# A change to a kernel

A Trainium2 kernel in Tile. Each change is traced through the code before it is run; then its result is given, and at the end why.

## The inputs

From the reference program:

~~~python
D_MODEL = 2048
BATCH = 1
SEQ = 256
DEPTH = 1
BRANCH_W = D_MODEL // 2
N_BRANCH = 4
NORM_EPS = 1e-6
HGRN_EXPAND = 128
HGRN_HEADS = BRANCH_W // HGRN_EXPAND
HGRN_CHUNK = 64
S5_GROUP = 16
S5_GROUPS = BRANCH_W // S5_GROUP
S5_STATE = 64
S5_DT_MIN = 1e-3
S5_DT_MAX = 1e-1
S5_MAX_RE = -1e-4
RWKV_HEAD = 64
RWKV_HEADS = BRANCH_W // RWKV_HEAD
RWKV_DECAY_LORA = 64
RWKV_A_LORA = 64
RWKV_SHIFT_W = 3 * BRANCH_W + RWKV_DECAY_LORA + RWKV_A_LORA
RWKV_DECAY_SCALE = 0.606531
RWKV_LN_EPS = 64e-5
M2_HEADDIM = 64
M2_HEADS = BRANCH_W // M2_HEADDIM
M2_GROUPS = 4
M2_STATE = 128
M2_CONV = 4
M2_CHUNK = 128
M2_CONV_CH = BRANCH_W + 2 * M2_GROUPS * M2_STATE
M2_NORM_EPS = 1e-5
IN_SPLITS = (BRANCH_W, BRANCH_W, BRANCH_W, BRANCH_W,
             BRANCH_W, BRANCH_W,
             RWKV_SHIFT_W, BRANCH_W,
             M2_CONV_CH, M2_HEADS, BRANCH_W,
             N_BRANCH * D_MODEL)
W_IN = sum(IN_SPLITS)
kernel_name = 'hybrid_hgrn2_s5_rwkv7_ssd_gated_block'
~~~

The reference program's inputs, by name, type and shape:

~~~text
x: float32 [1, 256, 2048]
norm_pre: float32 [1, 2048]
norm_post: float32 [1, 2048]
w_in: float32 [1, 2048, 21648]
gate_bias: float32 [1, 4, 2048]
w_up: float32 [1, 4, 1024, 2048]
w_out: float32 [1, 2048, 2048]
hgrn_lb_logits: float32 [1, 1024]
hgrn_norm: float32 [1, 1024]
s5_a_re: float32 [1, 64, 64]
s5_a_im: float32 [1, 64, 64]
s5_log_dt: float32 [1, 64]
s5_b_re: float32 [1, 64, 64, 16]
s5_b_im: float32 [1, 64, 64, 16]
s5_c_re: float32 [1, 64, 16, 64]
s5_c_im: float32 [1, 64, 16, 64]
s5_d: float32 [1, 1024]
s5_w_glu: float32 [1, 1024, 1024]
s5_b_glu: float32 [1, 1024]
rwkv_mu: float32 [1, 3200]
rwkv_w0: float32 [1, 1024]
rwkv_w2: float32 [1, 64, 1024]
rwkv_a0: float32 [1, 1024]
rwkv_a2: float32 [1, 64, 1024]
rwkv_k_k: float32 [1, 1024]
rwkv_k_a: float32 [1, 1024]
rwkv_r_k: float32 [1, 1024]
rwkv_ln_w: float32 [1, 1024]
rwkv_ln_b: float32 [1, 1024]
m2_conv_w: float32 [1, 4, 2048]
m2_conv_b: float32 [1, 2048]
m2_dt_bias: float32 [1, 16]
m2_a_log: float32 [1, 16]
m2_d: float32 [1, 16]
m2_norm: float32 [1, 1024]
~~~

## The kernel

This version passes the check below. Parts that the changes do not touch are left out, as marked.

~~~python
import math
import sys
from collections import deque
from contextlib import ExitStack
import concourse.bass as bass
import concourse.tile as tile
from concourse import mybir
from concourse._compat import with_exitstack
from concourse.masks import make_identity
F32 = mybir.dt.float32
F32R = mybir.dt.float32r
I8 = mybir.dt.int8
BF16 = mybir.dt.bfloat16
AF = mybir.ActivationFunctionType
ALU = mybir.AluOpType
AX = mybir.AxisListType
PSUM = bass.MemoryType.PSUM
DRAM = bass.MemoryType.DRAM
D = 2048
W = 1024
KT = D // 128
NI = W // 128
DECAY = 0.606531
MAGIC = 12582912.0
TWO_PI_DOWN = 6.2831850051879883
HALF_PI = 1.5707963267948966
NEG_BIG = -3.0e38
C_QA, C_FA, C_IA, C_ZA = 0, 1024, 2048, 3072
C_UB, C_ZB = 4096, 5120
C_R, C_K, C_V, C_WD = 6144, 7168, 8192, 9216
C_ZC = 9344
C_XBC, C_DT, C_ZD = 10368, 12416, 12432
C_G = 13456
PAR = {}
_PAR_ROWS = []
# ... lines 36 to 45 left out
NPAR = 384
NSLOT = 37
SLOT = 1024
RAW_BUFS = 3
LAG = 1
BANKS = 4
BLOCKED = -1
LATENCY = 0.12
PE_GAP = 0.0
DMA_RATE = 220e3
HL_BUFS = 4
AHEAD = 3.7
SLACK = 1.0
_TABLES = {"exp": (AF.Exp, AF.Tanh), "ln": (AF.Ln,), "sigmoid": (AF.Sigmoid, AF.Tanh), "sqrt": (AF.Sqrt,),
           "silu": (AF.Silu, AF.Sin, AF.Tanh), "gelu": (AF.Gelu_apprx_tanh, AF.Tanh)}
_TABLE = {AF.Exp: "exp", AF.Ln: "ln", AF.Sigmoid: "sigmoid", AF.Tanh: "exp", AF.Silu: "silu", AF.Sqrt: "sqrt",
          AF.Sin: "silu", AF.Gelu_apprx_tanh: "gelu"}
class _Kern:
    def __init__(self, ctx, tc, drams):
# ... lines 65 to 67 left out
        self.const = ctx.enter_context(tc.tile_pool(name="const", bufs=1))
        self.wpool = ctx.enter_context(tc.tile_pool(name="wpool", bufs=3))
        self.slots = ctx.enter_context(tc.tile_pool(name="slots", bufs=NSLOT))
        self.small = ctx.enter_context(tc.tile_pool(name="small", bufs=1))
        self.dr = ctx.enter_context(tc.tile_pool(name="dr", bufs=1, space=DRAM))
        self.psg = ctx.enter_context(tc.tile_pool(name="psg", bufs=2, space=PSUM))
        self.psb = ctx.enter_context(tc.tile_pool(name="psb", bufs=BANKS, space=PSUM))
# ... lines 75 to 83 left out
        self.last = None
# ... lines 85 to 87 left out
    def big(self, shape, dtype=F32, name="t"):
        self.n += 1
        n = 1
        for x in shape[1:]:
            n *= x
        assert n <= SLOT
        t = self.slots.tile(shape, dtype, tag="slot", name=f"{name}_{self.n}")
        self.tiles.append(t)
        return t
    @staticmethod
    def live(tiles):
        for i in range(len(tiles) - 1, -1, -1):
            if sys.getrefcount(tiles[i]) <= 2:
                del tiles[i]
        return len(tiles)
    def room(self, n):
        return self.live(self.tiles) + n <= NSLOT
    def wait(self, n):
        for _ in range(100):
            if self.room(n):
                return
            yield BLOCKED
    def wait_banks(self, n):
        for _ in range(100):
            if self.live(self.banks) + n <= BANKS:
                return
            yield BLOCKED
    def fm(self, name, n=2):
        return [self.big([128, 4, 256], name=f"{name}{j}") for j in range(n)]
    def sm(self, shape, tag, dtype=F32, bufs=1):
        self.n += 1
        return self.small.tile(shape, dtype, tag=tag, name=f"{tag}_{self.n}", bufs=bufs)
    def bank(self, shape=None):
        self.n += 1
        t = self.psb.tile(shape or [128, 512], F32, tag="pb", name=f"pb_{self.n}")
        self.banks.append(t)
        return t
    def dram(self, shape, name):
        return self.dr.tile(shape, F32, tag=name, name=name)
    @staticmethod
    def _n(ap):
        n = 1
        for x in ap.shape[1:]:
            n *= x
        return n
# ... lines 133 to 162 left out
    def act(self, out, in_, func, **kw):
        t = _TABLE.get(func)
        cost = 0.06 + self._n(out) * 0.87e-3 + (0.09 if "accum_out" in kw else 0.0)
        if t is not None and func not in _TABLES.get(self.table, ()):
            if func == AF.Sin:
                self.nc.scalar.preload_act_table_set("silu_and_others")
            self.table = t
            self.t_act += 1.3
        ins = [in_] + [x for x in (kw.get("scale"), kw.get("bias")) if hasattr(x, "tensor")]
        self.book("t_act", cost, out, ins)
        if "accum_out" in kw:
            self.done_at[kw["accum_out"].tensor.name] = "t_act", self.t_act
        return self.nc.scalar.activation(out=out, in_=in_, func=func, **kw)
    def _dve(self, out, ins, ns):
        self.book("t_dve", 0.06 + ns * 1e-3, out, ins)
        self.last = out.tensor
    def tt(self, out, in0, in1, op):
        self._dve(out, (in0, in1), self._n(out) * 1.045)
        return self.nc.vector.tensor_tensor(out=out, in0=in0, in1=in1, op=op)
    def mul(self, out, in0, in1):
        return self.tt(out, in0, in1, ALU.mult)
    def add(self, out, in0, in1):
        return self.tt(out, in0, in1, ALU.add)
    def sub(self, out, in0, in1):
        return self.tt(out, in0, in1, ALU.subtract)
    def stt(self, out, in0, scalar, in1, op0, op1, **kw):
        self._dve(out, (in0, in1), self._n(out) * 1.045)
        return self.nc.vector.scalar_tensor_tensor(out=out, in0=in0, scalar=scalar, in1=in1, op0=op0, op1=op1, **kw)
    def ts(self, out, in0, s1, s2, op0, op1=None):
        self._dve(out, (in0,), self._n(out) * 0.53)
        if op1 is None:
            return self.nc.vector.tensor_scalar(out=out, in0=in0, scalar1=s1, scalar2=None, op0=op0)
        return self.nc.vector.tensor_scalar(out=out, in0=in0, scalar1=s1, scalar2=s2, op0=op0, op1=op1)
    def recip(self, out, in_):
        self._dve(out, (in_,), self._n(out) * 6.4)
        return self.nc.vector.reciprocal(out=out, in_=in_)
    def scan(self, out, data0, data1):
        self._dve(out, (data1,), self._n(out) * 2.09)
        return self.nc.vector.tensor_tensor_scan(out=out, data0=data0, data1=data1, initial=0.0,
                                                 op0=ALU.mult, op1=ALU.add)
    def rsum(self, out, in_, axis=AX.X):
        self._dve(out, (in_,), self._n(in_) * 1.045)
        return self.nc.vector.tensor_reduce(out=out, in_=in_, op=ALU.add, axis=axis)
    def pick(self, out, mask, data):
        self._dve(out, (), self._n(out) * 1.045)
        return self.nc.vector.copy_predicated(out, mask, data)
    def mm(self, out, lhsT, rhs, start=True, stop=True, **kw):
        n = self._n(rhs)
        if rhs.dtype == F32R:
            cost = n * 0.427e-3 if n >= 256 else n * 1.67e-3
        else:
            cost = max(n * 1.67e-3 * min(out.shape[0], 128) / 128, 0.027)
        self.book("t_pe", cost + PE_GAP * (1 if rhs.dtype == F32R else 2), out, (lhsT, rhs))
        return self.nc.tensor.matmul(out, lhsT, rhs, start=start, stop=stop, **kw)
    def tr(self, out, in_, b=0):
        p = in_.shape[0]
        self.book("t_pe", 0.109, out, (in_,))
        return self.nc.tensor.transpose(out, in_, self.ident[b:b + p, b:b + p])
    def zero(self, out):
        self.book("t_sw", 0.06 + self._n(out) * 0.83e-3, out, ())
        return self.nc.gpsimd.memset(out, 0.0)
    def select(self, ap, **kw):
        self.book("t_sw", 0.07 + self._n(ap) * 1.05e-3, ap, (ap,))
        return self.nc.gpsimd.affine_select(out=ap, in_=ap, **kw)
    def ld(self, out, in_):
        self.book_dma("t_sw", 1.2, out, in_)
        return self.nc.gpsimd.dma_start(out=out, in_=in_)
    def ldx(self, out, in_):
        if self.soft:
            return self.ld(out, in_)
        self.book_dma("t_sp", 0.5, out, in_)
        return self.nc.sync.dma_start(out=out, in_=in_)
    def st(self, out, in_):
        self.book_dma("t_act", 0.06, out, in_)
        return self.nc.scalar.dma_start(out=out, in_=in_)
    def par(self, name, i):
        o = PAR[name][0]
        return self.pt[:, o + i:o + i + 1]
    def parv(self, name):
        o, r = PAR[name]
        return self.pt[:, o:o + r]
    def split(self, hi, lo, src):
        self.act(hi, src, AF.Copy)
        self.sub(lo, src, hi.bitcast(F32))
    def rstd(self, out, ss, n, eps):
        self.ts(out, ss, 1.0 / n, eps, ALU.mult, ALU.add)
        self.act(out, out, AF.Sqrt)
        self.recip(out, out)
def setup_consts(K):
# ... lines 252 to 254 left out
    K.pt = c.tile([128, NPAR], F32, name="pt")
# ... lines 256 to 271 left out
    K.ones = c.tile([128, 1], F32, name="ones")
    nc.gpsimd.memset(K.ones, 1.0)
    K.halfpi = c.tile([128, 1], F32, name="halfpi")
    nc.gpsimd.memset(K.halfpi, HALF_PI)
    K.ind = c.tile([128, 2, 32], F32, name="ind")
# ... lines 277 to 280 left out
    K.m64 = c.tile([128, 512], BF16, name="m64")
    nc.gpsimd.memset(K.m64, 1.0)
    nc.gpsimd.memset(K.m64[:, 0:512:64], 0.0)
    K.m256 = c.tile([128, 512], BF16, name="m256")
    nc.gpsimd.memset(K.m256, 1.0)
    nc.gpsimd.memset(K.m256[:, 0:512:256], 0.0)
    K.causal = c.tile([128, 128], F32, name="causal")
# ... lines 288 to 290 left out
    K.lmask = c.tile([128, 7, 64], I8, name="lmask")
# ... lines 292 to 303 left out
    K.omu = c.tile([128, 25], F32, name="omu")
# ... lines 305 to 309 left out
    ps = K.bank()
# ... lines 311 to 314 left out
def head_sum(K, ps, i, sq):
    q, g = i % 4, i // 4
    K.mm(ps[32 * q:32 * q + 32, 0:256], K.ind[:, g, :], sq[g][:, q, :], start=(g == 0), stop=(g == 1))
def bcast_heads(K, dst, src):
    for g in range(2):
        for e in range(2):
            K.ld(dst[g][64 * e:64 * e + 64], src[:, 2 * g + e, :].unsqueeze(0).to_broadcast([64, 4, 256]))
def rwkv_branch(K, rw):
# ... lines 323 to 362 left out
        K.act(P[g], cs[g], AF.Exp, scale=-DECAY)
        yield 0
        K.act(Pi[g], cs[g], AF.Exp, scale=DECAY)
        yield 0
    yield from K.wait_banks(1)
    ps = K.bank()
# ... lines 369 to 402 left out
    ps = K.bank()
# ... lines 404 to 445 left out
    for key in ("r", "k", "wda"):
# ... lines 447 to 453 left out
        GB.append(K.big([128, 8, 2, 64], name=f"GB{c}"))
        bkT.append(K.big([128, 16, 64], name=f"bkT{c}") if c < 3 else None)
# ... lines 456 to 500 left out
    XA = K.big([128, 32, 32], name="XA")
    X = K.big([128, 32, 32], name="XT")
    tmp = K.big([128, 1024], name="invtmp")
# ... lines 504 to 520 left out
    TT = [K.big([128, 16, 64], name=f"TT{q}") for q in range(2)]
# ... lines 522 to 541 left out
        ps = [K.bank([128, 8, 32]) for _ in range(2)]
# ... lines 543 to 561 left out
        ps = K.bank([128, 16, 32])
# ... lines 563 to 574 left out
    Y = [None, None]
# ... lines 576 to 592 left out
    def put_v(q, pps):
        for g in range(2):
            for o in range(2):
                for e in range(2):
                    vb = 64 * (1 - e)
                    for dup in range(2):
                        K.act(Ws[2 * q + o][e][vb:vb + 64, 4 * g:4 * g + 4, dup, :],
                              pps[g][64 * o:64 * o + 64, :, e, :], AF.Copy)
                    yield 0
# ... lines 602 to 680 left out
        st = K.sm([128, 2, 16], "lnst")
# ... lines 682 to 731 left out
    K.lb = t
def hgrn_half(K, g, load):
# ... lines 734 to 744 left out
    K.act(T1, T1, AF.Exp, scale=-1.0)
    yield 0
    K.act(T1, T1, AF.Ln, bias=K.ones)
# ... lines 748 to 759 left out
    K.act(T2, T2, AF.Exp, scale=-1.0)
    yield 0
    K.act(T2, T2, AF.Ln, bias=K.ones)
# ... lines 763 to 775 left out
    K.act(k, f, AF.Sigmoid, scale=-1.0)
# ... lines 777 to 783 left out
    K.act(q, q, AF.Copy, scale=128.0 ** -0.5)
# ... lines 785 to 795 left out
    E, X, PS = {0: None}, {0: (k2, q2)}, {}
    def decay(h):
        e = K.big([128, 1024], name="E")
        ev, cv = rows(e, h), rows(c2, h)
        K.sub(ev, cv, cv[:, :, h - 1:h].to_broadcast([128, 512 // h, 2 * h]))
        E[h] = e
    def exps(h):
        ev = rows(E[h], h)
        K.act(ev[:, :, h:], ev[:, :, h:], AF.Exp)
        K.act(ev[:, :, :h], ev[:, :, :h], AF.Exp, scale=-1.0)
    def scale(h):
        e = E.pop(h)
        ev = rows(e, h)
        K.mul(ev[:, :, h:], ev[:, :, h:], rows(q2, h)[:, :, h:])
        K.mul(ev[:, :, :h], ev[:, :, :h], rows(k2, h)[:, :, :h])
        X[h] = (e, e)
# ... lines 812 to 828 left out
    def take(n, h):
        ps = PS.pop(h)
        if h < 64:
            K.pick(accd, K.lmask[:, n:n + 1, :].to_broadcast([128, 8, 64]), ps)
        elif h == 64:
            K.act(acc[0:64, :, 64:128], ps[0:64], AF.Copy)
        else:
            K.act(soff, ps, AF.Copy)
# ... lines 837 to 862 left out
        ps = K.bank([128, 4, 128])
# ... lines 864 to 888 left out
def tail_tm(K, o, j, norm, ohl):
    f = K.big([128, 4, 256], name="tf")
    for i2 in range(2):
        yield from K.wait_banks(1)
        ps = K.bank([128, 2, 256])
# ... lines 894 to 904 left out
        K.sub(t[:, :, 256:512], f[:, 2 * i2:2 * i2 + 2, :], t[:, :, 0:256].bitcast(F32))
def mamba_steps(K, dtr):
    nc = K.nc
    d = K.d
    hp = K.sm([16, 4], "hp")
    K.ldx(hp[:, 0:1], d["m2_dt_bias"].rearrange("o h -> h o"))
    K.ldx(hp[:, 1:2], d["m2_a_log"].rearrange("o h -> h o"))
    K.dbc = K.sm([128, 16], "dbc")
    K.ldx(K.dbc, d["m2_d"].to_broadcast([128, 16]))
    wa = K.big([16, 4, 256], name="mrow")
    wb = K.big([16, 4, 256], name="mrow")
    xx, e, z, z2 = [wa[:, j] for j in range(4)]
    dt, acs, m128, ex = [wb[:, j] for j in range(4)]
    nc.gpsimd.memset(m128, 1.0)
    nc.gpsimd.memset(m128[:, 0:256:128], 0.0)
    yield 1
    K.act(hp[:, 2:3], hp[:, 1:2], AF.Exp)
    K.act(xx, dtr, AF.Identity, bias=hp[:, 0:1])
    K.act(e, xx, AF.Abs)
    K.act(e, e, AF.Exp, scale=-1.0)
    yield 1
    K.ts(hp[:, 2:3], hp[:, 2:3], -1.0, None, ALU.mult)
    K.ts(z2, e, 2.0, None, ALU.add)
    K.recip(z2, z2)
    yield 0
    K.mul(z, e, z2)
    K.mul(z2, z, z)
    yield 0
    K.ts(dt, z2, 1.0 / 17, 1.0 / 15, ALU.mult, ALU.add)
    K.mul(dt, dt, z2)
    for n in (13, 11, 9, 7, 5, 3):
        K.stt(dt, dt, 1.0 / n, z2, ALU.add, ALU.mult)
        if n == 9:
            yield 0
    yield 0
    K.stt(dt, dt, 1.0, z, ALU.add, ALU.mult)
    K.ts(xx, xx, 0.0, None, ALU.max)
    K.stt(dt, dt, 2.0, xx, ALU.mult, ALU.add)
    yield 0
    K.ts(e, dt, hp[:, 2:3], None, ALU.mult)
    K.scan(acs, m128, e)
    K.dacs = K.dram([16, 256], "dacs")
    K.ld(K.dacs, acs)
    te, ea = ex[:, 0:128], ex[:, 128:256]
    yield 1
    K.act(te, acs[:, 0:128], AF.Exp, scale=-1.0, bias=acs[:, 127:128])
    K.act(ea, acs[:, 128:256], AF.Exp)
    yield 1
    tm = K.sm([128, 6, 16], "mtm")
    yield from K.wait_banks(1)
    ps = K.bank([128, 32, 16])
    for n, ap in enumerate((dt[:, 0:128], dt[:, 128:256], acs[:, 0:128], acs[:, 128:256], te, ea)):
        K.tr(ps[:, n, :], ap)
    yield 1
    K.act(tm, ps[:, 0:6, :], AF.Copy)
    K.mtm = tm
def mamba_half(K, g, load):
# ... lines 962 to 970 left out
        dk.append(K.big([128, 8, 128], name=f"dk{ci}"))
        K.ldx(dk[ci], K.dacs[hs, 128 * ci:128 * ci + 128].unsqueeze(0).to_broadcast([128, 8, 128]))
    yield from K.wait_banks(2)
    ps = K.bank([128, 2, 2, 128])
# ... lines 975 to 988 left out
        ps = K.bank([128, 8, 64])
        pps.append(ps)
        pf = ps.rearrange("p h k -> p (h k)")
# ... lines 992 to 1012 left out
    xe, st = xst[:, 0], xst[:, 1]
# ... lines 1014 to 1020 left out
    ps = K.bank([128, 8, 64])
# ... lines 1022 to 1030 left out
        ps = K.bank([128, 8, 64])
# ... lines 1032 to 1041 left out
    ps = K.bank([128, 8, 64])
# ... lines 1043 to 1049 left out
    yield 0
def mamba_tail(K, j, zs):
    o = K.o["d", j].rearrange("p b h k -> p b (h k)")
    ss = K.sm([128, 2, 2], "mss", bufs=2)
# ... lines 1054 to 1083 left out
    K.nc.vector.tensor_copy(out=ti, in_=k)
# ... lines 1085 to 1091 left out
    lre, dt, dre, dim_, mag, phi, den, cr, ci, t0, t1, t2, kk, em = [p[:, j] for j in range(14)]
    K.ts(lre, are, -1e-4, None, ALU.min)
    ld = K.sm([2, 32], "s5ld")
# ... lines 1095 to 1109 left out
    ps = K.bank()
# ... lines 1111 to 1146 left out
    K.act(t1, phi, AF.Sin, scale=TWO_PI_DOWN)
    K.act(t2, phi, AF.Sin, scale=math.pi)
# ... lines 1149 to 1168 left out
    K.s5 = {"phi": phi, "mag": mag}
# ... lines 1170 to 1184 left out
        hi = K.big([128, 8, 128], F32R, name="bh")
        lo = K.big([128, 8, 128], F32R, name="bl")
# ... lines 1187 to 1241 left out
def s5_load(K, i, du, duhl):
    us = K.big([128, 4, 256], F32R, name="us")
    bs = K.big([128, 2, 4, 128], F32R, name="bs")
    for p in range(2):
        K.ld(us[64 * p:64 * p + 64], duhl[i].rearrange("j p r t -> (p r) j t"))
        K.ld(bs[64 * p:64 * p + 64].rearrange("r m j c -> r (m j) c"),
             K.s5["B"][i, :, :, p:p + 2].rearrange("m j p r c -> (p r) (m j) c"))
    cu = K.big([128, 4, 256], name="cu")
    ld = K.ldx if i else K.ld
    ld(cu[:, 0:2].rearrange("p a b -> p (a b)")[:, 0:384].rearrange("p (n c) -> p n c", c=128), K.s5["C"][i])
    K.ldx(cu[:, 2], du[:, i, :])
    K.s5[i] = us, bs, cu
def split_g(K, i, g):
    if i % 2 == 0:
        K.o["ghl"][i // 2] = K.big([128, 2, 512], F32R, name="ghl")
    t = K.o["ghl"][i // 2]
    K.act(t[:, i % 2, 0:256], g, AF.Copy)
    yield 1
    K.sub(t[:, i % 2, 256:512], g, t[:, i % 2, 0:256].bitcast(F32))
def s5_tile(K, i, du, duhl, dg):
    nc = K.nc
    S = K.s5
# ... lines 1264 to 1273 left out
    for hh in range(2):
# ... lines 1275 to 1277 left out
        A, F = ph[:, 0], ph[:, 1]
# ... lines 1279 to 1322 left out
        py = K.bank([128, 2, 256])
# ... lines 1324 to 1345 left out
class _Unit:
    def __init__(self, kind, w, kt, c0, nc_, mv, done, need=()):
        self.kind, self.w, self.kt, self.c0, self.nc_ = kind, w, kt, c0, nc_
        self.mv, self.done, self.need = mv, done, need
        self.kc = {("fm", 256): 4, ("fm", 128): 8, ("tm", 512): 2}[(kind, nc_)]
        self.nch = kt // self.kc
        self.ps = None
        self.pre = None
        self.half = None
        self.cols = None
        self.held = []
class _Job:
    def __init__(self, name, gen, prio, ready):
        self.name, self.gen, self.prio, self.ready = name, gen, prio, ready
        self.stamp = 0.0
        self.blocked = False
class _Stream:
    def __init__(self, K):
        self.K = K
        self.units = []
        self.jobs = []
        self.after = {}
        self.done = set()
        self.step = 0
    def start(self, name, gen, prio, delay=1, after=None):
        if after is not None and after not in self.done:
            self.after.setdefault(after, []).append((name, gen, prio, delay))
            return
        self.jobs.append(_Job(name, gen, prio, self.step + delay))
        self.jobs.sort(key=lambda j: j.prio)
    def stage(self, job):
        K = self.K
        K.stage_end = 0.0
        n = next(job.gen)
        job.blocked = n == BLOCKED
        job.ready = self.step + abs(n)
        job.stamp = K.stage_end if n > 0 else 0.0
    def can(self, job):
        return job.ready <= self.step and job.stamp <= self.K.t_pe + SLACK
    def advance(self, job):
        try:
            self.stage(job)
            return True
        except StopIteration:
            self.jobs.remove(job)
            self.done.add(job.name)
            for a in self.after.pop(job.name, ()):
                self.start(*a)
            return False
    def finish(self, name):
        while name not in self.done:
            job = next((j for j in self.jobs if j.name == name), None)
            if job is None:
                pred = next(p for p, l in self.after.items() if any(a[0] == name for a in l))
                self.finish(pred)
                continue
            while self.advance(job):
                if job.blocked:
                    for other in [j for j in self.jobs if j is not job]:
                        self.advance(other)
    def run_jobs(self):
        K = self.K
        while max(K.t_dve, K.t_act) <= K.t_pe + AHEAD:
            for job in self.jobs:
                if self.can(job):
                    self.advance(job)
                    break
            else:
                return
    def load(self, j):
        u, c = self.chunks[j]
        K = self.K
        t = K.wpool.tile([128, u.kc, u.nc_], F32, tag="raw", name=f"raw{j}", bufs=RAW_BUFS)
        k0 = c * u.kc * 128
        K.t_sp = max(K.t_sp, self.split_end.pop(j - RAW_BUFS, 0.0))
        soft, K.soft = K.soft, False
        K.ldx(t, u.w[k0:k0 + u.kc * 128, u.c0:u.c0 + u.nc_].rearrange("(k p) c -> p k c", p=128))
        K.soft = soft
        self.raw[j] = t
        self.loaded = j
    def split(self, j):
        u, c = self.chunks[j]
        K = self.K
        hi = K.wpool.tile([128, u.kc, u.nc_], F32R, tag="hi", name=f"hi{j}", bufs=HL_BUFS)
        lo = K.wpool.tile([128, u.kc, u.nc_], F32R, tag="lo", name=f"lo{j}", bufs=HL_BUFS)
        K.t_act = max(K.t_act, self.ends.pop(j - HL_BUFS, 0.0))
        m = u.cols or u.nc_
        K.split(hi[:, :, 0:m], lo[:, :, 0:m], self.raw.pop(j)[:, :, 0:m])
        self.split_end[j] = K.t_dve
        self.hl[j] = (hi, lo)
    def products(self, j):
        u, c = self.chunks[j]
        K = self.K
        hi, lo = self.hl.pop(j)
        need = u.need.get(c, ()) if isinstance(u.need, dict) else u.need if c == 0 else ()
        if any(n not in self.done for n in need):
            self.evacuate(True)
            for n in need:
                self.finish(n)
        if c == 0:
            if u.pre:
                u.pre()
            K.n += 1
            if len(self.pgs) > 1:
                K.t_pe = max(K.t_pe, K.read_at.get(self.pgs.popleft(), ("", 0.0))[1] + LATENCY)
            u.ps = K.psg.tile([128, 2, 512], F32, tag="pg", name=f"pg{K.n}")
            self.pgs.append(u.ps.tensor.name)
            if u.half is not None:
                u.ps = [u.ps[:, 0], K.bank()]
            elif u.kind == "fm":
                u.ps = u.ps[:, 0:u.nc_ // 128, 0:256]
        ps = u.ps
        if u.half is not None and c >= u.nch - HL_BUFS:
            u.held.append((c, hi, lo))
            self.tm(u, c, hi, lo, (0,))
            if c == u.nch - 1:
                u.half(0, ps[0])
                for h in u.held:
                    self.tm(u, *h, (1,))
                self.pending.append((self.step, u))
            return
        if u.kind == "tm":
            self.tm(u, c, hi, lo, (0, 1))
        elif j < 2:
            for n, (w, z) in enumerate(((hi, 0), (lo, 0), (hi, 256))):
                for kk in range(u.kc):
                    k = c * u.kc + kk
                    for f in range(u.nc_ // 128):
                        K.mm(ps[:, f, :], w[:, kk, 128 * f:128 * f + 128], u.mv(k)[:, z:z + 256],
                             start=(k == 0 and n == 0), stop=False)
        else:
            for kk in range(u.kc):
                k = c * u.kc + kk
                first, last = k == 0, k == u.kt - 1
                m = u.mv(k)
                for f in range(u.nc_ // 128):
                    fs = slice(128 * f, 128 * f + (u.cols or 128))
                    K.mm(ps[0:u.cols or 128, f, :], hi[:, kk, fs], m[:, 0:256], start=first, stop=False)
                    K.mm(ps[0:u.cols or 128, f, :], hi[:, kk, fs], m[:, 256:512], start=False, stop=False)
                    K.mm(ps[0:u.cols or 128, f, :], lo[:, kk, fs], m[:, 0:256], start=False, stop=last)
        self.ends[j] = K.t_pe
        if c == u.nch - 1:
            self.pending.append((self.step, u))
    def tm(self, u, c, hi, lo, ths):
        for kk in range(u.kc):
            k = c * u.kc + kk
            m = u.mv(k)
            for th in ths:
                hh = m[:, 128 * th:128 * th + 128]
                hl = m[:, 256 + 128 * th:256 + 128 * th + 128]
                ps = u.ps[th] if u.half is not None else u.ps[:, th, :]
                self.K.mm(ps, hh, hi[:, kk, :], start=(k == 0), stop=False)
                self.K.mm(ps, hh, lo[:, kk, :], start=False, stop=False)
                self.K.mm(ps, hl, hi[:, kk, :], start=False, stop=(k == u.kt - 1))
    def evacuate(self, flush=False):
        while self.pending and (flush or self.pending[0][0] < self.step):
            u = self.pending.popleft()[1]
            self.evacs.append(_Job("evac", u.done(u.ps), 0, self.step))
            u.ps = None
        for e in list(self.evacs):
            while flush or self.can(e):
                try:
                    self.stage(e)
                except StopIteration:
                    self.evacs.remove(e)
                    break
    def prepare(self):
        self.chunks = [(u, c) for u in self.units for c in range(u.nch)]
        self.pgs = deque()
        self.raw, self.hl, self.ends, self.split_end, self.pending, self.evacs = {}, {}, {}, {}, deque(), []
        self.loaded = -1
        self.loads(RAW_BUFS)
    def loads(self, end):
        for j in range(self.loaded + 1, min(end, len(self.chunks))):
            self.load(j)
    def begin(self, j):
        self.step = -HL_BUFS
        self.split(j)
        self.loads(j + 1 + RAW_BUFS)
    def loop(self, split, done):
        n = len(self.chunks)
        la = HL_BUFS - 1
        for s in range(split, n + la):
            self.step = s - la
            if s < n:
                self.split(s)
            self.loads(s + 1 + RAW_BUFS - LAG)
            if s - la >= done:
                self.products(s - la)
            self.evacuate(s == n + la - 1)
            self.run_jobs()
def prologue(K, x, hh):
# ... lines 1538 to 1546 left out
    rs = K.sm([128, 2], "xrs")
    nc.vector.memset(rs, 1.0)
    K.act(rs, rs, AF.Sqrt)
    nc.vector.memset(ss, 0.0)
    junk = K.big([128, 1024], name="junk")
    junk2 = K.big([128, 1024], name="junk")
    for c in range(2):
        K.act(junk, xt[0][c], AF.Square, accum_out=ss[:, 0, c:c + 1])
        n = 1024 - 512 * c
        K.stt(junk2[:, 0:n], xt[1][c][:, 0:n], 1.0, xt[1][c][:, 0:n], ALU.mult, ALU.mult, accum_out=ss[:, 1, c:c + 1])
    K.act(junk[:, 512:1024], xt[1][1][:, 512:1024], AF.Square, accum_out=ss[:, 1, 2:3])
    del junk, junk2
# ... lines 1559 to 1563 left out
    def scale(c, b):
        s = slice(512 * (c % 2), 512 * (c % 2) + 512)
        x = xt[b][c // 2][:, s]
        if c > 1 and b == 0:
            K.act(x, x, AF.Copy, scale=rs[:, 0:1])
        else:
            K.ts(x, x, rs[:, b:b + 1], None, ALU.mult)
    scale(1, 0)
    scale(1, 1)
    ps = K.bank()
    K.tr(ps[:, 0:16], npt)
    npc = K.const.tile([128, 16], F32, name="npc")
# ... lines 1576 to 1580 left out
    def transposes(k2):
        ps = banks[k2] = K.bank([128, 2, 256])
        for kk in range(2):
            for b in range(2):
                c = 128 * ((2 * k2 + kk) % 8)
                o, x = ps[:, kk, 128 * b:128 * b + 128], xt[b][k2 // 4][:, c:c + 128]
                if k2 < 2:
                    K.mm(o, x, diag[:, b, :])
                else:
                    K.tr(o, x)
    def split(k2):
        ps = banks.pop(k2)
        for kk in range(2):
            k = 2 * k2 + kk
            K.act(hh[k2][:, kk, 0:256], ps[:, kk, :], AF.Copy, scale=npc[:, k:k + 1])
        for kk in range(2):
            k = 2 * k2 + kk
            K.stt(hh[k2][:, kk, 256:512], ps[:, kk, :], npc[:, k:k + 1], hh[k2][:, kk, 0:256].bitcast(F32),
                  ALU.mult, ALU.subtract)
    K.act(npc, ps[:, 0:16], AF.Copy)
# ... lines 1601 to 1629 left out
def hybrid_block_kernel(ctx: ExitStack, tc: tile.TileContext, *args):
    d = dict(zip(_INS + ["out"], args))
    nc = tc.nc
    ctx.enter_context(tc.manual_schedule())
    K = _Kern(ctx, tc, d)
    S = _Stream(K)
    w_in, w_up, w_out = d["w_in"][0], d["w_up"][0], d["w_out"][0]
    hh = [K.big([128, 2, 512], F32R, name=f"h{j}") for j in range(8)]
    hmv = lambda k: hh[k // 2][:, k % 2, :]
    pro = prologue(K, d["x"], hh)
    next(pro)
    rw = {}
    def shift_done(dst, i0, f0, nf, then=None):
        def done(ps):
            S.finish("consts")
            tmp = K.big([128, 2, 256], name="ev") if dst in spilled else None
            mt = K.big([128, 257 * nf], name="evm")
            m = mt.rearrange("p (f t) -> p f t", f=nf)
            nc.vector.memset(m[:, :, 0:1], 0.0)
            for f in range(nf):
                K.act(m[:, f, 1:257], ps[:, f, :], AF.Copy, scale=K.par("mu", f0 + f))
            yield 0
            for f in range(nf):
                if tmp is not None:
                    o = tmp[:, f, :]
                else:
                    o = dst() if i0 is None else dst()[i0 // 4][:, i0 % 4 + f, :]
                K.stt(o, ps[:, f, :], K.omu[:, f0 + f:f0 + f + 1], m[:, f, 0:256], ALU.mult, ALU.add)
            if tmp is not None:
                K.ld(spilled[dst][:, i0:i0 + 2], tmp)
            if then:
                then()
        return done
    def lazy(store, key, make):
        def get():
            if key not in store:
                store[key] = make()
            return store[key]
        return get
    spilled = {"x": K.dram([128, 8, 256], "dx"), "bc": K.dram([128, 8, 256], "dbc"), "q": K.dram([128, 8, 256], "dq"),
               "f": K.dram([128, 8, 256], "df"), "v": K.dram([128, 2, 1024], "dv"),
               "u": K.dram([128, 8, 256], "du"), "uhl": K.dram([8, 4, 2, 32, 256], "duhl"), "g": K.dram([128, 8, 256], "dg"), "rv": K.dram([128, 8, 256], "drv")}
    rw["dv"] = spilled["rv"]
    def conv_done(key, i0, f0, then=None):
        def done(ps):
            t = K.big([128, 2, 256], name="ev")
            for f in range(2):
                i = f0 + f
                K.act(t[:, f, :], ps[:, f, :], AF.Identity, scale=K.par("conv_w", 48 + i), bias=K.par("conv_b", i))
            yield 0
            for j in range(3):
                if j == 2:
                    yield 0
                for f in range(2):
                    K.stt(t[:, f, 3 - j:256], ps[:, f, 0:253 + j], K.par("conv_w", 16 * j + f0 + f), t[:, f, 3 - j:256],
                          ALU.mult, ALU.add)
            yield 1
            K.act(t, t, AF.Silu)
            K.st(spilled[key][:, i0:i0 + 2], t)
            if then:
                then()
        return done
    def plain_done(key, i0):
        def done(ps):
            ev = K.big([128, 2, 256], name="ev")
            yield 0
            K.act(ev, ps, AF.Copy)
            K.st(spilled[key][:, i0:i0 + 2], ev)
        return done
    def u_done(i0):
        def done(ps):
            ev = K.big([128, 2, 256], name="ev")
            hl = K.big([128, 2, 2, 256], F32R, name="uhl")
            K.act(hl[:, 0], ps, AF.Copy)
            K.act(ev, ps, AF.Copy)
            K.st(spilled["u"][:, i0:i0 + 2], ev)
            yield 1
            K.sub(hl[:, 1], ev, hl[:, 0].bitcast(F32))
            for p in range(2):
                for f in range(2):
                    K.ld(spilled["uhl"][i0 + f, :, p], hl[:, p, f].bitcast(F32))
            K.u_ready = i0 + 2
        return done
    def tm_copy_done(key, j, then=None):
        def done(ps):
            ev = K.big([128, 2, 512], name="ev")
            yield 0
            K.act(ev, ps, AF.Copy)
            K.st(spilled[key][:, :, 512 * j:512 * j + 512], ev)
            if then:
                then()
        return done
    ohl = {}
    def omv(b):
        return lambda k: ohl[b][k // 2][:, k % 2, :]
    def new_ohl(b, n):
        if b not in ohl:
            ohl.clear()
            ohl[b] = []
        while len(ohl[b]) <= n:
            ohl[b].append(K.big([128, 2, 512], F32R, name=f"o{b}{len(ohl[b])}"))
    def zfm_done(b, key, j):
        def done(ps):
            zs = K.big([128, 2, 256], name="zs")
            yield 0
            K.act(zs, ps, AF.Silu)
            def post():
                o = K.o[key][j // 2]
                K.mul(zs, zs, o[:, 2 * (j % 2):2 * (j % 2) + 2, :])
                yield 1
                new_ohl(b, j)
                t = ohl[b][j]
                K.act(t[:, :, 0:256], zs, AF.Copy)
                yield 1
                K.sub(t[:, :, 256:512], zs, t[:, :, 0:256].bitcast(F32))
                if j == 3:
                    K.o.pop(key)
            S.start(f"z{b}{j}", post(), -2, after="c" if key == "c" else f"glu{j}")
        return done
    def ztm_done(b, key, j):
        def done(ps):
            zs = K.big([128, 2, 512], name="zs")
            yield 0
            K.act(zs, ps, AF.Silu)
            def post():
                if b == 3:
                    yield from mamba_tail(K, j, zs)
                    o = K.o[key, j].rearrange("p b h k -> p b (h k)")
                else:
                    o = K.o[key, j]
                    K.mul(o, o, zs)
                    yield 1
                new_ohl(b, 2 * j + 1)
                yield from tail_tm(K, o, j, ("hgrn_norm", "", "", "m2_norm")[b], ohl[b])
                K.o.pop((key, j))
            S.start(f"z{b}{j}", post(), -2, after=f"{key}{j}")
# ... lines 1766 to 1769 left out
    def gate_done(b, j):
        def done(ps):
            g = K.big([128, 2, 512], name="gate")
            gb = gates.pop((b, j))
            yield 0
            K.add(g, ps, gb.unsqueeze(1).to_broadcast([128, 2, 512]))
            yield 1
            K.act(g, g, AF.Tanh, scale=0.5)
            gates[b, j] = g
        return done
    def up_done(b, j, first, last):
        def done(ps):
            yield 0
            g = gates.pop((b, j))
            if first:
                merged[j] = K.big([128, 2, 512], name="merged")
                K.stt(merged[j], g, 1.0, ps, ALU.add, ALU.mult)
            else:
                K.stt(g, g, 1.0, ps, ALU.add, ALU.mult)
                yield 0
                K.add(merged[j], merged[j], g)
            if last:
                S.start(f"mT{j}", merge_tail(merged[j]), -4)
        return done
    def merge_tail(m):
        for i2 in range(2):
            t = K.big([128, 2, 512], F32R, name="mhl")
            mhl.append(t)
            yield from K.wait_banks(1)
            ps = K.bank([128, 2, 256])
            for ii in range(2):
                for th in range(2):
                    c = 128 * (2 * i2 + ii)
                    K.tr(ps[:, ii, 128 * th:128 * th + 128], m[:, th, c:c + 128])
            yield 1
            K.act(t[:, :, 0:256], ps, AF.Copy, scale=0.5)
            yield 1
            K.stt(t[:, :, 256:512], ps, 0.5, t[:, :, 0:256].bitcast(F32), ALU.mult, ALU.subtract)
            del ps, t
    def load_g():
        yield from K.wait(S5_EARLY // 2 + 3)
        ev = K.big([128, S5_EARLY, 256], name="ev")
        K.ldx(ev, spilled["g"][:, 0:S5_EARLY])
        yield 2
        for i in range(S5_EARLY):
            yield from split_g(K, i, ev[:, i, :])
    def glu_done(j):
        def done(ps):
            ev = K.big([128, 2, 256], name="ev")
            for f in range(2):
                K.act(ev[:, f, :], ps[:, f, :], AF.Sigmoid, bias=K.par("b_glu", 2 * j + f))
            def post():
                if j == 0:
                    K.o["g"] = K.fm("g5")
                g = K.o["g"][j // 2][:, 2 * (j % 2):2 * (j % 2) + 2, :]
                h = K.o["ghl"][j].bitcast(F32)
                K.add(g, h[:, :, 0:256], h[:, :, 256:512])
                K.mul(g, g, ev)
                yield 0
            S.start(f"glu{j}", post(), -2)
            yield 0
        return done
    fin = {}
    def out_scale(j, th, ps):
        K.mul(fin["y"][j][:, th, :], ps, fin["np"][j // 2][:, 512 * (j % 2):512 * (j % 2) + 512])
    def out_done(j):
        def done(ps):
            yield 0
            fin["y"].append(K.big([128, 2, 512], name="yo"))
            for th in range(2):
                K.act(fin["junk"][:, th, :], ps[:, th, :], AF.Square, accum_out=fin["ss"][:, th, j:j + 1])
                out_scale(j, th, ps[:, th, :])
                yield 0
            if j == 2:
                for th in range(2):
                    K.rsum(fin["rs"][:, th:th + 1], fin["ss"][:, th, 0:3])
                K.ts(fin["rs"], fin["rs"], 1.0 / D, 1e-6, ALU.mult, ALU.add)
        return done
    def out_last(th, ps):
# ... lines 1849 to 1856 left out
        for j in range(4):
            y = fin["y"][j][:, th, :]
            w = 256 if j in (0, 3) else 512
            for c in range(0, 512, w):
                o = 512 * j + c
                K.stt(y[:, c:c + w], y[:, c:c + w], rs, fin["x"][th][j // 2][:, o % 1024:o % 1024 + w], ALU.mult, ALU.add)
                nc.sync.dma_start(out=d["out"][0, 128 * th:128 * th + 128, o:o + w], in_=y[:, c:c + w])
    def load_mamba(g):
        x = K.big([128, 4, 256], name="mx")
        bc = K.big([128, 4, 256], name="mbc")
        K.ldx(x, spilled["x"][:, 4 * g:4 * g + 4])
        K.ldx(bc[:, 0:2], spilled["bc"][:, 2 * g:2 * g + 2])
        K.ldx(bc[:, 2:4], spilled["bc"][:, 4 + 2 * g:4 + 2 * g + 2])
        return x, bc
    def load_hgrn(g):
        f = K.big([128, 4, 256], name="hf")
        q = K.big([128, 4, 256], name="hq")
        v = K.big([128, 2, 512], name="hv")
        K.ldx(f, spilled["f"][:, 4 * g:4 * g + 4])
        K.ldx(q, spilled["q"][:, 4 * g:4 * g + 4])
        K.ldx(v, spilled["v"][:, :, 512 * g:512 * g + 512])
        return q, f, v
    def start_s5():
        S.start("s5s", s5_setup(K), 5, 1, after="consts")
        prev = "s5s"
        for i in range(8):
            gen = s5_tile(K, i, spilled["u"], spilled["uhl"], spilled["g"])
            S.start(f"s5{i}", gen, PRIO_S5, 0, after=prev if i != S5_EARLY else "c")
            prev = f"s5{i}"
        K.o["ghl"] = {}
        S.start("b", load_g(), 5, 1, after=B_AFTER)
    U = S.units
    add = U.append
    for j in range(4):
        add(_Unit("fm", w_in, KT, C_UB + 256 * j, 256, hmv, u_done(2 * j)))
    def start_mamba():
        S.start("d0", mamba_half(K, 0, load_mamba), 0, 0, after="dt")
        S.start("d1", mamba_half(K, 1, load_mamba), 0, 0, after=D1_AFTER)
    def dt_done(ps):
        dtr = K.sm([128, 256], "row")[0:16]
        yield 0
        K.act(dtr, ps[0:16, 0, :], AF.Copy)
        S.start("dt", mamba_steps(K, dtr), 0)
    add(_Unit("fm", w_in, KT, C_DT, 128, hmv, dt_done))
    U[-1].cols = 16
    for j in range(8):
        add(_Unit("fm", w_in, KT, C_XBC + 256 * j, 256, hmv,
                  conv_done("x" if j < 4 else "bc", 2 * (j % 4), 2 * j, start_mamba if j == 7 else None)))
    add(_Unit("fm", w_in, KT, C_WD, 128, hmv,
              shift_done(lazy(rw, "wda", lambda: K.sm([128, 256], "wda")), None, 24, 1)))
    for key, c, f0 in (("k", C_K, 8), ("r", C_R, 0), ("v", C_V, 16)):
        for j in range(4):
            def then(key=key):
                rw[key + "_done"] = True
                if key == "k":
                    S.start("c", rwkv_branch(K, rw), 1)
            add(_Unit("fm", w_in, KT, c + 256 * j, 256, hmv,
                      shift_done("rv" if key == "v" else lazy(rw, key, lambda key=key: K.fm(key)), 2 * j, f0 + 2 * j, 2,
                                 then if j == 3 else None)))
    for key, c in (("q", C_QA), ("f", C_FA)):
        for j in range(4):
            add(_Unit("fm", w_in, KT, c + 256 * j, 256, hmv, plain_done(key, 2 * j)))
    def start_rest():
        S.start("a0", hgrn_half(K, 0, load_hgrn), PRIO_A, 0, after="c")
        S.start("a1", hgrn_half(K, 1, load_hgrn), PRIO_A, 0, after="a0")
    for j in range(2):
        add(_Unit("tm", w_in, KT, C_IA + 512 * j, 512, hmv, tm_copy_done("v", j, start_rest if j == 1 else None)))
    def gate_unit(b, j):
        u = _Unit("tm", w_in, KT, C_G + D * b + 512 * j, 512, hmv, gate_done(b, j))
        def pre():
            gb = gates[b, j] = K.sm([128, 512], "gb")
            K.ldx(gb, d["gate_bias"][0, b:b + 1, 512 * j:512 * j + 512].to_broadcast([128, 512]))
        u.pre = pre
        add(u)
    def up_unit(b, j, first, last):
        zs = {2 * i: (f"z{b}{i}",) for i in range(2)} if b in (0, 3) else {i: (f"z{b}{i}",) for i in range(4)}
        add(_Unit("tm", w_up[b], NI, 512 * j, 512, omv(b), up_done(b, j, first, last), need=zs))
    def z_units(b, key):
        if b in (0, 3):
            for j in range(2):
                add(_Unit("tm", w_in, KT, (C_ZA, 0, 0, C_ZD)[b] + 512 * j, 512, hmv, ztm_done(b, key, j)))
        else:
            for j in range(4):
                add(_Unit("fm", w_in, KT, (0, C_ZB, C_ZC)[b] + 256 * j, 256, hmv, zfm_done(b, key, j)))
    for b, key in ((3, "d"), (2, "c")):
        z_units(b, key)
        for j in range(4):
            gate_unit(b, j)
            up_unit(b, j, b == 3, False)
    z_units(0, "a")
    for j in range(GATES_A):
        gate_unit(0, j)
    z_units(1, "g")
    for j in range(4):
        if j + GATES_A < 4:
            gate_unit(0, j + GATES_A)
        up_unit(0, j, False, False)
    for j in range(3):
        gate_unit(1, j)
# ... lines 1956 to 1959 left out
    for j in range(4):
        up_unit(1, j, False, True)
    last_up = U[-1].done
    def out_end(ps):
        out_last(1, ps[1])
        yield 0
# ... lines 1966 to 1985 left out
    K.ident = K.const.tile([128, 128], F32, name="ident")
# ... lines 1987 to 2009 left out
    K.soft = SOFT
# ... lines 2011 to 2013 left out
PRIO_A = 3
SOFT = True
B_AFTER = "a1"
GATES_A = 4
ROOM = 6
S5_EARLY = 4
WARM = 31
def consts_job(consts):
    for _ in consts:
        yield 0
_INS = ['x', 'norm_pre', 'norm_post', 'w_in', 'gate_bias', 'w_up', 'w_out', 'hgrn_lb_logits', 'hgrn_norm',
# ... lines 2025 to 2027 left out
_OUTS = [((1, 256, 2048), 'float32')]
def kernel(**inputs):
# ... lines 2030 to 2036 left out
    for name in _INS:
        a = _np.ascontiguousarray(inputs[name])
        arrays[f"in_{name}_dram"] = a
        args.append(nc.dram_tensor(f"in_{name}_dram", a.shape, _mybir.dt.from_np(a.dtype), kind="ExternalInput").ap())
    for i, (shape, dtype) in enumerate(_OUTS):
        dt = _mybir.dt.from_np(_np.dtype(dtype))
        args.append(nc.dram_tensor(f"out_{i}_dram", shape, dt, kind="ExternalOutput").ap())
# ... lines 2044 to 2049 left out
~~~

## The check

Each version is built for the chip and then run in the instruction-level simulator with its race detector on. The run must end, and the outputs must be finite and agree with the reference within bounds. A version can fail by a data race, a semaphore race, a deadlock, NaN or inf, wrong values, a read of memory that it has not written, or a refusal by the build. The simulator fills memory that was never written with NaN and refuses most reads of bytes that still belong to an earlier tile. Tile gives a tile its slot at its first write; tiles of one tag take their slots in the order in which the code first writes them, while other ready work may be reordered; a deadlock over slots is found when the kernel is built.

## Change 1, to the kernel above

~~~diff
--- before.py
+++ after.py
@@ -1453,7 +1453,7 @@
             if u.half is not None:
                 u.ps = [u.ps[:, 0], K.bank()]
             elif u.kind == "fm":
-                u.ps = u.ps[:, 0:u.nc_ // 128, 0:256]
+                u.ps = u.ps[:, 0:u.nc_ // 128, :]
         ps = u.ps
         if u.half is not None and c >= u.nch - HL_BUFS:
             u.held.append((c, hi, lo))
@@ -1467,12 +1467,14 @@
         if u.kind == "tm":
             self.tm(u, c, hi, lo, (0, 1))
         elif j < 2:
+            if c == 0:
+                K.nc.vector.memset(ps[:, :, 256:512], 0.0)
             for n, (w, z) in enumerate(((hi, 0), (lo, 0), (hi, 256))):
                 for kk in range(u.kc):
                     k = c * u.kc + kk
                     for f in range(u.nc_ // 128):
-                        K.mm(ps[:, f, :], w[:, kk, 128 * f:128 * f + 128], u.mv(k)[:, z:z + 256],
-                             start=(k == 0 and n == 0), stop=False)
+                        K.mm(ps[:, f, z:z + 256], w[:, kk, 128 * f:128 * f + 128], u.mv(k)[:, z:z + 256],
+                             start=(k == 0 and n == 0), stop=False, skip_group_check=True)
         else:
             for kk in range(u.kc):
                 k = c * u.kc + kk
@@ -1480,9 +1482,12 @@
                 m = u.mv(k)
                 for f in range(u.nc_ // 128):
                     fs = slice(128 * f, 128 * f + (u.cols or 128))
-                    K.mm(ps[0:u.cols or 128, f, :], hi[:, kk, fs], m[:, 0:256], start=first, stop=False)
-                    K.mm(ps[0:u.cols or 128, f, :], hi[:, kk, fs], m[:, 256:512], start=False, stop=False)
-                    K.mm(ps[0:u.cols or 128, f, :], lo[:, kk, fs], m[:, 0:256], start=False, stop=last)
+                    pf = ps[0:u.cols or 128, f, :]
+                    if not last:
+                        K.mm(pf, hi[:, kk, fs], m, start=first, stop=False, skip_group_check=True)
+                    K.mm(pf[:, 0:256], lo[:, kk, fs], m[:, 0:256], start=False, stop=False, skip_group_check=True)
+                    if last:
+                        K.mm(pf, hi[:, kk, fs], m, start=False, stop=True, skip_group_check=True)
         self.ends[j] = K.t_pe
         if c == u.nch - 1:
             self.pending.append((self.step, u))
@@ -1639,24 +1644,31 @@
     pro = prologue(K, d["x"], hh)
     next(pro)
     rw = {}
+    def join(ps, name="ev"):
+        t = K.big([128, ps.shape[1], 256], name=name)
+        t = t[0:ps.shape[0]]
+        K.act(t, ps[:, :, 256:512], AF.Copy)
+        K.add(t, ps[:, :, 0:256], t)
+        return t
     def shift_done(dst, i0, f0, nf, then=None):
         def done(ps):
             S.finish("consts")
-            tmp = K.big([128, 2, 256], name="ev") if dst in spilled else None
+            s = join(ps)
+            yield 0
             mt = K.big([128, 257 * nf], name="evm")
             m = mt.rearrange("p (f t) -> p f t", f=nf)
             nc.vector.memset(m[:, :, 0:1], 0.0)
             for f in range(nf):
-                K.act(m[:, f, 1:257], ps[:, f, :], AF.Copy, scale=K.par("mu", f0 + f))
+                K.act(m[:, f, 1:257], s[:, f, :], AF.Copy, scale=K.par("mu", f0 + f))
             yield 0
             for f in range(nf):
-                if tmp is not None:
-                    o = tmp[:, f, :]
+                if dst in spilled:
+                    o = s[:, f, :]
                 else:
                     o = dst() if i0 is None else dst()[i0 // 4][:, i0 % 4 + f, :]
-                K.stt(o, ps[:, f, :], K.omu[:, f0 + f:f0 + f + 1], m[:, f, 0:256], ALU.mult, ALU.add)
-            if tmp is not None:
-                K.ld(spilled[dst][:, i0:i0 + 2], tmp)
+                K.stt(o, s[:, f, :], K.omu[:, f0 + f:f0 + f + 1], m[:, f, 0:256], ALU.mult, ALU.add)
+            if dst in spilled:
+                K.ld(spilled[dst][:, i0:i0 + 2], s)
             if then:
                 then()
         return done
@@ -1672,17 +1684,20 @@
     rw["dv"] = spilled["rv"]
     def conv_done(key, i0, f0, then=None):
         def done(ps):
+            s = join(ps, "evs")
+            yield 0
             t = K.big([128, 2, 256], name="ev")
             for f in range(2):
                 i = f0 + f
-                K.act(t[:, f, :], ps[:, f, :], AF.Identity, scale=K.par("conv_w", 48 + i), bias=K.par("conv_b", i))
+                K.act(t[:, f, :], s[:, f, :], AF.Identity, scale=K.par("conv_w", 48 + i), bias=K.par("conv_b", i))
             yield 0
             for j in range(3):
                 if j == 2:
                     yield 0
                 for f in range(2):
-                    K.stt(t[:, f, 3 - j:256], ps[:, f, 0:253 + j], K.par("conv_w", 16 * j + f0 + f), t[:, f, 3 - j:256],
+                    K.stt(t[:, f, 3 - j:256], s[:, f, 0:253 + j], K.par("conv_w", 16 * j + f0 + f), t[:, f, 3 - j:256],
                           ALU.mult, ALU.add)
+            del s
             yield 1
             K.act(t, t, AF.Silu)
             K.st(spilled[key][:, i0:i0 + 2], t)
@@ -1691,17 +1706,14 @@
         return done
     def plain_done(key, i0):
         def done(ps):
-            ev = K.big([128, 2, 256], name="ev")
-            yield 0
-            K.act(ev, ps, AF.Copy)
-            K.st(spilled[key][:, i0:i0 + 2], ev)
+            yield 0
+            K.ld(spilled[key][:, i0:i0 + 2], join(ps))
         return done
     def u_done(i0):
         def done(ps):
-            ev = K.big([128, 2, 256], name="ev")
+            ev = join(ps)
             hl = K.big([128, 2, 2, 256], F32R, name="uhl")
-            K.act(hl[:, 0], ps, AF.Copy)
-            K.act(ev, ps, AF.Copy)
+            K.act(hl[:, 0], ev, AF.Copy)
             K.st(spilled["u"][:, i0:i0 + 2], ev)
             yield 1
             K.sub(hl[:, 1], ev, hl[:, 0].bitcast(F32))
@@ -1730,9 +1742,10 @@
             ohl[b].append(K.big([128, 2, 512], F32R, name=f"o{b}{len(ohl[b])}"))
     def zfm_done(b, key, j):
         def done(ps):
-            zs = K.big([128, 2, 256], name="zs")
-            yield 0
-            K.act(zs, ps, AF.Silu)
+            yield 0
+            zs = join(ps, "zs")
+            yield 0
+            K.act(zs, zs, AF.Silu)
             def post():
                 o = K.o[key][j // 2]
                 K.mul(zs, zs, o[:, 2 * (j % 2):2 * (j % 2) + 2, :])
@@ -1815,9 +1828,10 @@
             yield from split_g(K, i, ev[:, i, :])
     def glu_done(j):
         def done(ps):
-            ev = K.big([128, 2, 256], name="ev")
+            ev = join(ps)
+            yield 0
             for f in range(2):
-                K.act(ev[:, f, :], ps[:, f, :], AF.Sigmoid, bias=K.par("b_glu", 2 * j + f))
+                K.act(ev[:, f, :], ev[:, f, :], AF.Sigmoid, bias=K.par("b_glu", 2 * j + f))
             def post():
                 if j == 0:
                     K.o["g"] = K.fm("g5")
@@ -1895,7 +1909,8 @@
     def dt_done(ps):
         dtr = K.sm([128, 256], "row")[0:16]
         yield 0
-        K.act(dtr, ps[0:16, 0, :], AF.Copy)
+        K.act(dtr, ps[0:16, 0, 256:512], AF.Copy)
+        K.add(dtr, ps[0:16, 0, 0:256], dtr)
         S.start("dt", mamba_steps(K, dtr), 0)
     add(_Unit("fm", w_in, KT, C_DT, 128, hmv, dt_done))
     U[-1].cols = 16
~~~

### Trace

1. The hunks, in order.
- `u.ps` of a feature-major (fm) unit widens from 256 to 512 columns per bank. Tag `pg`, tile `[128, 2, 512]`, is unchanged.
- Chunks j = 0, 1: a VectorE memset of columns 256:512 at c == 0. The third product now goes to columns 256:512.
- Other chunks: a 512-wide product `hi @ m` plus a 256-wide `lo` product, with their order swapped at the last k.
- `join`: a new slot tile, an ACT copy of the upper half, and a DVE add of the lower half.
- `shift_done`, `conv_done`: they read `s` instead of `ps`.
- `plain_done`: join, and a store through `K.ld`.
- `u_done`: `ev` from join, and `hl` is cut from `ev`.
- `zfm_done`, `glu_done`: join, then the activation in place.
- `dt_done`: two-part sum into `dtr`.

2. PSUM geometry. A run of 512 fp32 is 2 KiB, so `ps[:, f, :]` is exactly one bank and f = 0, 1 are separate banks. The 512-column product writes 512 fp32, the single-bank limit. The moving operand `hmv(k)` is `hh[k // 2][:, k % 2, :]`, shape `[128, 512]`, within the 128×512 maximum. `omv` and `ghl` tiles are also `[128, 2, 512]`. The glu unit's `mv` is in left-out lines; the old code already sliced it to 512. Widths agree.

3. Written bits, chunk 0. Unit 0 has kt = 16, kc = 4, nch = 4. At c = 0, n = 0, kk = 0, f = 0: start is true, output columns 0:256 of bank 0. The Trainium skill's PSUM page says such a matmul clears the bits of the whole 2 KiB bank over the written quadrants, then sets the written columns. For f = 1 the same happens in bank 1. n = 0, kk = 1..3 adds. n = 1 adds `lo` to 0:256. n = 2, k = 0, columns 256:512: start is false and the bits are clear, so it overwrites; kk = 1..3 then adds. Could a stale bit spoil it? The start clears it, and even if it were set the data is the memset's 0. No later start hits these banks, because `k == 0 and n == 0` holds once per bank.

4. Chunk 1 (k = 4..7) has no start anywhere and every written column has its bit set, so it adds. Chunks 2 and 3 take the else branch with first false: 512-wide add of `hi·[mh|ml]`, then `lo·mh` on 0:256. At k = 15 `lo` comes first, then `hi` with stop=True. Each product occurs once: hi·mh, hi·ml, lo·mh, as before.

5. A later unit: k = 0 issues the 512-wide start, setting bits over the whole bank, and then `lo` adds. Is there a unit whose first k is also last, so that no start is issued? `kt` is KT = 16 or NI = 8, so no. For dt, `u.cols` is 16: lhsT is 16 columns and output is `ps[0:16, 0, :]`; both halves of partitions 0:15 are written.

6. The memset. VectorE may write 4-byte data to PSUM, and the dtype is fp32. It shares a bank with PE writes at columns 0:256 that do not overlap it. Does anything order them? Dependencies within one tensor are kept per bank between two engines, and the first matmul follows in program order. No collision follows.

7. `join` operands. `K.act(t, ps[:, :, 256:512], AF.Copy)` goes PSUM to SBUF, `[128, nf, 256]` on both sides. `K.add(t, ps[:, :, 0:256], t)` has one PSUM input and one SBUF input, so the one-PSUM-tensor limit is kept. The in-place output has the same pattern as in1. `t[0:ps.shape[0]]` is all 128 partitions. ACT and DVE reads of the same bank are linked through `t`, so they are not simultaneous. For dt, `dtr` is `[16, 256]` against `ps[0:16, 0, ...]`, which matches.

8. Does every fm consumer combine the halves? Printed fm units use `u_done`, `dt_done`, `conv_done`, `shift_done`, `plain_done`, `zfm_done`; `glu_done` is changed too. Unit kinds "tm" keep `u.ps[:, th, :]` and whole-tile reads; `half` takes the first branch. No printed consumer is missed.

9. `shift_done` values. `m` comes from the finished sum `s` at columns 1:257, with column 0 zeroed. For "rv", `o = s[:, f, :]` is both output and in0, same addresses, after `m` was read from it; in1 is `m`. For wda, nf = 1, `s[:, 0, :]` is `[128, 256]` and `m` has 257 columns. For k and r, `dst` is a function, hashable, and not in `spilled`. The old `tmp` has no remaining reader.

10. `conv_done`. At j = 0, `t[:, f, 3:256]` and `s[:, f, 0:253]` are both 253 wide; at j = 2, 255 and 255. `del s` follows the last read. `u_done`: hi is cast from the full sum and lo is `ev` minus hi, so hi + lo reproduces `ev`. `zfm_done` and `glu_done` read `zs`/`ev` only after the join, elementwise in place.

11. `plain_done` now stores through gpsimd, source SBUF fp32 and destination fp32, with no cast. Could `load_hgrn` read DRAM before it lands? `K.ldx(f, spilled["f"]...)` reads a DRAM tile, whose dependency is tracked, and it waits on completion.

12. Slots. The pool holds 37. Shift for k, r and wda gains one tile (`s` beside `mt`), and conv gains one until `del s`. Rv keeps two, and plain and u keep their counts. Shift yields only 0, so `can(e)` stays true and its evacuation ends in the same call; conv drops `s` before its `yield 1`. The extra tile is therefore short-lived and no job allocates in between.

13. Accounting. `t = t[0:ps.shape[0]]` rebinds the name, so the caller holds a slice. `live` drops a tile when `sys.getrefcount(tiles[i]) <= 2`. If a slice does not keep the tile object, `zs` of `zfm_done` stops being counted while `post` still needs it: up to four tiles for branch 1, waiting on `glu{j}`. `load_g` then asks `K.wait(S5_EARLY // 2 + 3)`, that is 5, and could be admitted up to four slots early. A first write could then wait for a tile whose last reader is issued later, a slot deadlock. Whether the slice keeps its parent, and whether the real peak exceeds 37 there, is not settled by printed lines. With `hh` 8, `zs` 4, `merged` 4, gates 4 and `ohl` 4, the printed residents are 24, and 29 with the 5 that `load_g` asks for; s5 tiles come on top. No overflow is shown.

14. Correction to step 12: `zfm_done` formerly allocated `zs` before `yield 0` and now after it; the count held is the same, only later.

15. Weighing. Arithmetic, written bits, bank sizes and operand rules all close. The riskiest new access is the start-less product into columns 256:512 in chunk 0. It closes with `start=(k == 0 and n == 0)` clearing the bank, plus the memset to 0.0. The remaining doubt is the slice returned by `join`, which may mislead the slot count and end in deadlock at the build. It is possible, not shown, so the forecast is a pass.

Verdict before the run: it passes the check (chance of passing: 66 in 100).

### Result

The version produced NaN or inf.

~~~text
NonfiniteError: dg_102 has 65536 nan elements, 50%
~~~

## Trying a fix

The message names the DRAM tensor dg with 65536 nan elements, 50%. That fits the read `K.ldx(ev, spilled["g"][:, 0:S5_EARLY])`: 128 * 4 * 256 = 131072 elements, of which 65536 are two unwritten groups of 128 * 256, likely those of s52 and s53. Nothing makes `load_g` follow s53: job "b" waits only for `B_AFTER`, "a1". `run_jobs` stops once `max(K.t_dve, K.t_act)` passes `K.t_pe + AHEAD`, and the `K.act` and `K.add` of `join` book more of that allowance, so the low-priority s5 jobs fall behind a chain that had left them time. A DRAM dependency cannot name a write issued later. A repair must add the missing predecessor. Raising a priority would only move the timing. s54 likewise waits only for "c" and perhaps needs its chain order.

~~~diff
--- before.py
+++ after.py
@@ -1891,4 +1891,8 @@
         K.ldx(v, spilled["v"][:, :, 512 * g:512 * g + 512])
         return q, f, v
+    def after_s5(name, gen):
+        while name not in S.done:
+            yield BLOCKED
+        yield from gen
     def start_s5():
         S.start("s5s", s5_setup(K), 5, 1, after="consts")
@@ -1896,8 +1900,10 @@
         for i in range(8):
             gen = s5_tile(K, i, spilled["u"], spilled["uhl"], spilled["g"])
+            if i == S5_EARLY:
+                gen = after_s5(prev, gen)
             S.start(f"s5{i}", gen, PRIO_S5, 0, after=prev if i != S5_EARLY else "c")
             prev = f"s5{i}"
         K.o["ghl"] = {}
-        S.start("b", load_g(), 5, 1, after=B_AFTER)
+        S.start("b", after_s5(f"s5{S5_EARLY - 1}", load_g()), 5, 1, after=B_AFTER)
     U = S.units
     add = U.append
~~~

With the guard, all four early stores are in program order before the read of dg, so Tile makes the load wait for them. A forced `finish("b")` sees BLOCKED and advances the other jobs, so s53 still completes and the loop ends. The new risk is a later schedule: several jobs pushed forward together could hold more than 37 slots, or a left-out consumer could have relied on the old timing. A pass is more likely than not. Chance of passing: 66 in 100.

The patched version passed the check.

The pass bears out that the load of g needed a link to s53, though both guards were added at once; the patched version was not run on a chip. The guard on "b" cures the fault. The guard on s54 was not tested alone and gives up its overlap with an unfinished s53. That s54 "needs its chain order" is a guess at the left-out body of `s5_tile`, and "low-priority s5 jobs" one at the unprinted `PRIO_S5`. That the costs booked by `join` are what made the s5 jobs fall behind is inferred: no schedule is printed, and the body of `book` is left out.

## Why change 1 failed

The deciding rule is in the code: `S.start` orders a job only by its `after` name, and Tile orders a read behind writes already traced, not behind later ones. Before the change, by the printed lines, only job priorities and modelled timing protected the read. On a chip, by the code's order, the load would fetch stale DRAM and feed `split_g` wrong values: real harm, not run.

The trace in hindsight. Step 13 went to `load_g`, but asked only whether `K.wait(S5_EARLY // 2 + 3)` counts slots rightly. It never asked who writes `spilled["g"]` before `K.ldx(ev, spilled["g"][:, 0:S5_EARLY])`. Step 11 put that very question for `plain_done` and closed it with a tracked dependency, which holds only if the write is traced first. The q, f and v data are stored by units whose evacuations come before or with `start_rest`; g has no such link. `S.start("b", load_g(), 5, 1, after=B_AFTER)` beside the s5 chain shows it. Step 15 then forecast a pass from arithmetic, written bits and operand rules, with the job order never checked.

Step 1 lists the added copy and add but never the shift in `book` costs, though `run_jobs` and `can` decide program order from them. The slot deadlock suspected in step 13 did not occur: this version built and ran. The patched version keeps the same `join` slice and passed, so no fault is shown there.

To carry over. Where a cost model decides the order in which jobs are traced, a change to instruction counts or engines calls for checking, for every DRAM read by a job, what fixes its writer before it in program order: an `after` or `done` link, direct or through a chain, or an order that the code sets whatever the costs, as it does for the stores of q, f and v. That includes jobs that the diff does not touch.
